# A change to a kernel

A Trainium2 kernel in raw Bass. Each change is traced through the code before it is run; then its result is given, and at the end why.

## The inputs

From the reference program:

~~~python
D_MODEL = 2048
BATCH = 1
SEQ = 256
DEPTH = 1
N_MIXERS = 2
N_META = 16
CONV_WIDTH = 31
HEAD_DIM = 64
N_HEADS = D_MODEL // HEAD_DIM
N_KV_HEADS = N_HEADS // 8
GROUP = N_HEADS // N_KV_HEADS
WINDOW = 128
BLOCK = 128
N_BUCKETS = 32
MAX_DISTANCE = 128
D_FF = ((8 * D_MODEL + 3 * 256 - 1) // (3 * 256)) * 256
QKV_WIDTH = (N_HEADS + 2 * N_KV_HEADS) * HEAD_DIM
RMS_EPS = 1e-6
LN_EPS = 1e-5
NEG_INF = -1e30
CHUNK = 64
CONV_WIDTH_2 = 1024
CONV_K = 3
SGU_WIDTH = 1024
SGU_HEADS = 8
SGU_HEAD_DIM = SGU_WIDTH // SGU_HEADS
SGU_BLOCK = 128
N_BRANCH = 2
IN_COLS = 3 * CONV_WIDTH_2 + 2 * SGU_WIDTH + N_BRANCH * D_MODEL
N_GROUPS = 4
EXPERTS_PER_GROUP = 4
N_EXPERTS = N_GROUPS * EXPERTS_PER_GROUP
TOP_K_INNER = 2
D_EXPERT = D_MODEL // 4
EPS = 1e-6
_drawn_inputs = setup_inputs
def setup_inputs(seed=0):
    out = dict(first_inputs(seed))
    for name, value in second_inputs(seed + 1).items():
        if name != "x":
            out[name + "_2"] = value
    return out
def setup_inputs(seed=0):
    import zlib
    import numpy as np
    out = dict(_drawn_inputs(seed))
    spreads = {}
    factors = {'norm_ffn_post': 3.191,
     'norm_mix_g_2': 3.529,
     'sgu_ln_g_2': 8.0,
     'sgu_ln_b_2': 29.941,
     'sgu_b_s_2': 6.987,
     'norm_ffn_g_2': 4.716,
     'b_router_group_2': 4.571,
     'b_router_expert_2': 64.0,
     'norm_final_g_2': 7.892}
    for name, (base, spread) in spreads.items():
        noise = np.random.default_rng([zlib.crc32(name.encode()), seed]).standard_normal(out[name].shape)
        drawn = base * np.exp(spread * noise) if base else spread * noise
        out[name] = jnp.asarray(drawn.astype(out[name].dtype))
    for name, factor in factors.items():
        out[name] = (out[name] * factor).astype(out[name].dtype)
    return out
~~~

## The kernel

This version passes the check below. Parts that the changes do not touch are left out, as marked.

~~~python
from contextlib import ExitStack, contextmanager
import concourse.bass as bass
from concourse import mybir
ALU = mybir.AluOpType
ACT = mybir.ActivationFunctionType
AX_X = mybir.AxisListType.X
F32 = mybir.dt.float32
F32R = mybir.dt.float32r
BF16 = mybir.dt.bfloat16
I32 = mybir.dt.int32
P = 128
PANEL = 2048
RING = 4
BANK = 512
ds = bass.ds
class Tally:
    def __init__(self, sem):
        self.sem, self.base, self.k = sem, 0, 0
    def mark(self, instruction):
        instruction.then_inc(self.sem, 1)
        self.k += 1
    def wait(self, eng, back=0):
        eng.wait_ge(self.sem, self.base + (self.k - back))
@contextmanager
def rounds(eng, count, *counted):
    before = [t.k for t, _ in counted]
    assert all(isinstance(t.base, int) and t.base == 0 for t, _ in counted)
    with eng.Fori(0, count) as i:
        for t, per in counted:
            t.base = i * per
        yield i
    for (t, per), k in zip(counted, before):
        assert t.k == k + per, (t.k - k, per)
        t.base, t.k = 0, k + per * count
# ... lines 35 to 41 left out
):
    D = x.shape[2]
    T = x.shape[1]
    META = meta_tokens.shape[0]
    TM = META + T
# ... lines 47 to 51 left out
    TAPS = conv_w_dw.shape[1]
# ... lines 53 to 57 left out
    HEADS = sgu_w_s_2.shape[1]
    SBLK = sgu_w_s_2.shape[2]
    HALF = SBLK // 2
    GROUPS = w_router_group_2.shape[2]
    EXPERTS = w_exp_gate_2.shape[1]
# ... lines 63 to 68 left out
    assert T == 2 * P and D == PANEL and SW == HEADS * P and SBLK == P and PAD >= 0 and CW == SW
    A = 0
    B = A + 2 * KT
    C = B + KT
# ... lines 73 to 75 left out
    BG = CH + 2 * CT
    U = BG + CT
    GT = U + CT
    UP = GT + 2 * KT
    G = UP + 2 * CT
    MOE = G + KT
# ... lines 82 to 88 stand in the diff
    F_END = F_UP + 4 * CT
    ctx = ExitStack()
    with ctx:
        arena_at = -(-nc.sbuf_base // 32) * 32
        def sb(name, shape, dt=F32):
            return ctx.enter_context(nc.sbuf_tensor(name, shape, dt))
        def sem(name):
            return ctx.enter_context(nc.semaphore(name))
        BIG = FT * T
        big = sb("big", [P, BIG])
# ... lines 99 to 106 left out
        tmp = sb("tmp", [P, TOK, D])
        gB = sb("gB", [P, D])
        act = sb("act", [P, 2, 2, T], F32R)
        vT = sb("vT", [P, 6, P])
        ident = sb("ident", [P, P])
        ones = sb("ones", [P, P])
        wsT = sb("wsT", [P, HEADS, P])
        bsB = sb("bsB", [P, HEADS, P])
        wr = sb("wr", [P, KT, GROUPS + EXPERTS])
        wk = sb("wk", [P, 7 * T])
        st = sb("st", [P, 96])
        sti = sb("sti", [P, 2], I32)
        brow = sb("brow", [P, GROUPS + EXPERTS])
        zrow = sb("zrow", [1, BANK], BF16)
        ps = ctx.enter_context(nc.psum_tensor("ps", [P, 8, BANK], F32))
# ... lines 122 to 127 left out
        cv = big[:, conv_at:conv_at + KT * T].rearrange("p (k c) -> p k c", k=KT)
        stage_at = conv_at + KT * T
        vst = big[:, stage_at:stage_at + 6 * P].rearrange("p (r c) -> p r c", r=6)
        wst = big[:, stage_at + 6 * P:stage_at + 6 * P + HEADS * P].rearrange("p (r c) -> p r c", r=HEADS)
# ... lines 132 to 140 left out
        xs = wk[:, 2 * T:5 * T].rearrange("p (s c) -> p s c", s=3)
# ... lines 142 to 153 left out
        tok_rows = tmp[:, 0, :]
        gsl = tmp[:, 1, 0:DE]
        hid = tmp[:, 1, DE:2 * DE]
        V_PRE, V_BIN, V_BDW, V_LG, V_LB, V_FPRE, V_MIX2 = 0, 16, 48, 64, 80, 96, 112
        V_DW = P
        V_CW2 = 5 * P
# ... lines 160 to 175 stand in the diff
        RS2, BIAS2 = 52, 54
        rsB = (tmp[:, 0, 0:T], big[:, pext_at + 2 * (T + 2):pext_at + 2 * (T + 2) + T])
        rs_d = tmp[:, 1, 0:T].rearrange("p (t c) -> p t c", t=TOK)
        assert pext_at + 2 * (T + 2) + T <= BIG
        usq_scr = big[:, 0:8 * BANK].rearrange("p (b c) -> p b c", b=8)
        x_d = tmp[:, 0, 0:T].rearrange("p (t c) -> p t c", t=TOK)
        meta_d = tmp[0:META, 0, T:T + META]
        FIRST_ROWS, FIRST_TURN = (4, 5, 6, 7), (3, 1, 2, 4)
        OHG = TOK * (GROUPS + EXPERTS) + 2 + 2 * 4 * TOK
# ... lines 185 to 195 left out
        bs_in = sem("bs_in")
        wr_in = sem("wr_in")
        gain_in = sem("gain_in")
# ... lines 199 to 203 left out
        ws_ready = sem("ws_ready")
# ... lines 205 to 209 left out
        turned = sem("turned")
# ... lines 211 to 217 left out
        prod_ready = sem("prod_ready")
        pool_conv = sem("pool_conv")
        shift_sum = sem("shift_sum")
        shift_ready = sem("shift_ready")
        recentred = sem("recentred")
# ... lines 223 to 229 stand in the diff
        ln_var = sem("ln_var")
        conv_done = sem("conv_done")
        sums_done = sem("sums_done")
        z_ready = sem("z_ready")
        zs_ready = sem("zs_ready")
        u_ready = sem("u_ready")
# ... lines 236 to 258 left out
        bias_in = sem("bias_in")
# ... lines 260 to 312 left out
        dve_own = sem("dve_own")
# ... lines 314 to 319 left out
        def _(sp):
            def panel(n, s, src, rows, first=False):
                slot = s % RING
                if not first:
                    if isinstance(n, int) and n + s - RING < B:
                        sp.wait_ge(lo_pool, n + s - RING + 1)
                    else:
                        sp.wait_ge(lo_ready, n + (s - RING - B + 1))
# ... lines 328 to 349 left out
            sp.dma_start(wst, sgu_w_s_2[0].rearrange("h i j -> i h j")).then_inc(ws_in, 16)
# ... lines 351 to 360 left out
            sp.dma_start(wr[:, :, 0:GROUPS], w_router_group_2[0].rearrange("(k p) g -> p k g", p=P)).then_inc(wr_in, 16)
# ... lines 362 to 424 left out
            for half in range(2):
                at = half * (D // 2)
                for t, done in enumerate((fin_t0, fin_t1)):
                    sp.wait_ge(done, 2 * half + 2)
                    sp.dma_start(out[0, t * P:(t + 1) * P, at:at + D // 2], tmp[:, t, at:at + D // 2]).then_inc(out_done, 16)
            sp.wait_ge(out_done, 64)
        @block.gpsimd
        def _(pool):
            own = Tally(pool_own)
            own.mark(pool.memset(ident[:, :], 0.0))
            pool.memset(ones[:, :], 1.0).then_inc(ones_ready, 1)
            pool.memset(zrow[:, :], 0.0).then_inc(ones_ready, 1)
            own.wait(pool)
            pool.affine_select(out=ident[:, :], in_=ident[:, :], compare_op=ALU.not_equal, fill=1.0, base=0,
                               pattern=[[-1, P]], channel_multiplier=1).then_inc(ident_ready, 1)
# ... lines 440 to 446 stand in the diff
            def pair_of(g, back):
                if isinstance(g, int):
                    return cv[:, 2 * (g - back):2 * (g - back) + 2, :]
# ... lines 450 to 458 stand in the diff
                pool.wait_ge(shift_ready, 1)
# ... lines 460 to 518 stand in the diff
                pool.wait_ge(add_done, added)
                pool.wait_ge(hi_ready, n + s + 1)
                pool.tensor_tensor(wlo[:, s, :], raw[:, s, :], whi[:, s, :], ALU.subtract).then_inc(lo_pool, 1)
            lo(C, 0, 8)
            lo(C, 1, 8)
            pool.wait_ge(post_done, 8)
            pool.dma_start(gB[:, :], norm_ffn_post.to_broadcast([P, D])).then_inc(gain_in, 16)
            lo(ZV, 0, 16)
            lo(ZV, 1, 16)
            pool.wait_ge(post_done, 16)
            pool.dma_start(gB[:, 0:SW], sgu_ln_g_2.to_broadcast([P, SW])).then_inc(gain_in, 16)
            pool.dma_start(gB[:, SW:2 * SW], sgu_ln_b_2.to_broadcast([P, SW])).then_inc(gain_in, 16)
            pool.wait_ge(v_ready, 2)
            pool.dma_start(gB[:, :], norm_ffn_g_2.to_broadcast([P, D])).then_inc(gain_in, 16)
# ... lines 533 to 545 left out
            pool.wait_ge(gain_in, 96)
            for t in range(TOK):
                for c in range(NC):
                    pool.wait_ge(add_done, 16 + t * NC + c + 1)
                    pool.tensor_tensor(tmp[:, t, c * BANK:(c + 1) * BANK], h[:, t, c * BANK:(c + 1) * BANK],
                                       gB[:, c * BANK:(c + 1) * BANK], ALU.mult).then_inc(xn_ready, 1)
            pool.wait_ge(xn_ready, 8)
            pool.dma_start(gB[:, :], norm_final_g_2.rearrange("(a d) -> a d", a=1).to_broadcast([P, D])).then_inc(gain_in, 16)
            pool.wait_ge(gain_in, 112)
            for c in range(NC):
                pool.wait_ge(fin_added, 2 * c + 2)
                pool.tensor_tensor(tmp[:, 1, c * BANK:(c + 1) * BANK], h[:, 1, c * BANK:(c + 1) * BANK],
                                   gB[:, c * BANK:(c + 1) * BANK], ALU.mult).then_inc(fin_gained, 1)
        @block.scalar
        def _(a):
            own = Tally(act_own)
            fn = nc.scalar.activation
            def hi(n, s):
# ... lines 564 to 566 left out
                fn(whi[:, s % 2, :], raw[:, s % RING, :], ACT.Copy).then_inc(hi_ready, 1)
            def expert_hi(n, s):
                a.wait_ge(whi_used, n + (s - 1 - MOE))
                a.wait_ge(lo_ready, n + (s - 1 - B))
                a.wait_ge(raw_in[s % RING], n * 4 + (16 * (s // RING) + 16))
                fn(whi[:, s % 2, :], raw[:, s % RING, :], ACT.Copy).then_inc(hi_ready, 1)
            def root(src, dst, scale, eps):
                fn(dst, src, ACT.Sqrt, bias=eps, scale=scale).then_inc(root_ready, 1)
# ... lines 575 to 579 left out
            a.dma_start(gB[0:META, :], meta_tokens).then_inc(meta_in, 16)
# ... lines 581 to 593 left out
            for k in range(KT):
# ... lines 595 to 598 left out
                a.wait_ge(turned, k + 1)
                fn(xTA[:, k, 0:TM], ps[:, k % 4, 0:TM], ACT.Copy,
                   scale=vcol[:, V_PRE + k:V_PRE + k + 1]).then_inc(xhi_ready, 1)
            def pair_u(g, back, m, tap):
                if isinstance(g, int):
                    return uext[:, 2 * (g - back) + m, tap:tap + T]
                return uext[:, ds(g * 2 + (m - 2 * back), 1), tap:tap + T].rearrange("p a c -> p (a c)")
            def tap_col(g, back, m, tap):
                return vcol[:, ds(g * 2 + (V_DW + tap * KT + m - 2 * back), 1)]
            def pair_prod(g):
# ... lines 609 to 617 stand in the diff
                else:
                    a.wait_ge(pool_conv, g + (1 - back))
                if not (isinstance(g, int) and g - back == 0):
                    a.wait_ge(sq_added, g - back)
                x = cv[:, 2 * (g - back):2 * (g - back) + 2, :] if isinstance(g, int) else cv[:, ds(g * 2 - 2 * back, 2), :]
                fn(sq_buf.rearrange("p (m c) -> p m c", m=2), x, ACT.Square).then_inc(sq_ready, 1)
            def pair_bias(g):
                if isinstance(g, int) and g == 2:
                    a.wait_ge(shift_sum, 1)
                    fn(negK, ps[:, 0, 0:T], ACT.Copy, scale=-1.0 / (2 * P)).then_inc(shift_ready, 1)
                    a.wait_ge(shift_ready, 1)
                else:
                    a.wait_ge(biasK_read, g - 2)
                for m in range(2):
                    fn(biasK[:, m, :], negK, ACT.Identity, bias=vcol[:, ds(g * 2 + (V_BDW + m), 1)]).then_inc(biasK_ready, 1)
# ... lines 633 to 645 left out
            def diagonals(first, count):
                for i in range(first, first + count):
                    m, q = divmod(i, PE_LAST)
                    fn(diag[:, i, :], ident[:, :], ACT.Copy,
                       scale=tap_col(PAIRS, 1, m, TAPS - PE_LAST + q)).then_inc(diag_ready, 1)
            a_group(0)
            a_group(1, (nothing, nothing, lambda: pair_prod(1)))
            a_group(2, (nothing, nothing, lambda: pair_prod(2), lambda: pair_bias(2)))
            a_group(3, (nothing, lambda: pair_bias(3), lambda: pair_prod(3), lambda: pair_sq(3, 3)))
            def steady(g):
                return (lambda: pair_sq(g, 3), lambda: pair_bias(g), lambda: pair_prod(g))
# ... lines 657 to 685 stand in the diff
                a.wait_ge(conv_done, 2 * PAIRS - 1 + m)
                fn(sq_buf[:, m * T:(m + 1) * T], cv[:, 2 * PAIRS - 2 + m, :], ACT.Square).then_inc(sq_ready, 1)
            a.wait_ge(ln_var, 1)
            root(rstdb, rstdb, 1.0, st[:, LN_EPS_AT:LN_EPS_AT + 1])
            fn(st[:, WARM + 4:WARM + 5], st[:, EPS_AT:EPS_AT + 1], ACT.Sigmoid)
            def silu_tile(j, s):
                a.wait_ge(z_ready, j + (s + 1))
                a.wait_ge(u_ready, j + (s - 1 + 2))
                fn(sg[:, s % 2, :], xs[:, s % 2, :], ACT.Sigmoid).then_inc(zs_ready, 1)
            def split_act(src, step, s, panel, ready=None):
                if ready is not None:
                    a.wait_ge(ready[0], ready[1])
                if panel is not None:
                    a.wait_ge(mm_done, panel - 1)
                fn(act[:, s % 2, 0, :], src, ACT.Copy).then_inc(act_hi, 1)
            def tile_of(v, j, s):
# ... lines 702 to 713 stand in the diff
                        hi(j + B, s + 2)
                    if not (last and s >= 2):
                        split_act(xs[:, s % 2, :], S_B, s, None, (u_ready, j + (s + 3 + 2)))
                    if not last:
                        silu_tile(j, s + 4)
# ... lines 719 to 721 left out
            b_group(KT - 4, last=True)
# ... lines 723 to 736 left out
            def row_squares(q, t):
                a.wait_ge(add_done, 8 * q + NC * (t + 1))
                fn(tmp[:, t, :], h[:, t, :], ACT.Square, accum_out=st[:, SS + t:SS + t + 1]).then_inc(ssq_ready, 1)
# ... lines 740 to 743 left out
            def pre(ssq_at, added):
                for t in range(TOK):
                    a.wait_ge(add_done, added - 4 * (TOK - 1 - t))
                    fn(tmp[:, t, :], h[:, t, :], ACT.Square, accum_out=st[:, SS + t:SS + t + 1]).then_inc(ssq_ready, 1)
                    a.wait_ge(ssq_ready, ssq_at + t + 1)
                    root(st[:, SS + t:SS + t + 1], st[:, RT + t:RT + t + 1], 1.0 / D, st[:, EPS_AT:EPS_AT + 1])
            def turn(count, gain, bank, n, panels):
                for k in range(KT):
                    if k in panels:
                        hi(n, panels[k])
                    a.wait_ge(turned, KT * count + k + 1 + (k + 1) % 2)
                    b = bank + k // 2 % 4
                    fn(xT5[:, k, 0:T], ps[:, b, k % 2 * T:k % 2 * T + T], ACT.Copy,
                       scale=vcol[:, gain + k:gain + k + 1]).then_inc(xhi_ready, 1)
# ... lines 758 to 763 left out
            def half(f, s, bank):
                a.wait_ge(feat_free, f + (s + 4 - 1))
                fn(t1[:, s % 2, :], ps[:, bank, T:2 * T], ACT.Copy).then_inc(feat_half, 1)
            def c_group(g, first=False):
                for s in range(4):
# ... lines 769 to 772 left out
                    if s % 2:
                        a.wait_ge(feat_free, g * 4 + (F_C + s + 4))
                        a.wait_ge(hid_ready, g * 2 + (s // 2 + 2 - 1))
                        fn(sg[:, s // 2, :], xs[:, s // 2, :], ACT.Sigmoid).then_inc(sig_c, 1)
# ... lines 777 to 800 left out
            for b in range(4):
                fn(vscr[:, b * BANK:(b + 1) * BANK], ps[:, b, :], ACT.Square,
                   scale=st[:, RS2 + b // 2:RS2 + b // 2 + 1]).then_inc(vsq, 1)
# ... lines 804 to 822 left out
            with a.Fori(0, (CT) // 4) as r:
                j = r * 4
                for s in range(4):
# ... lines 826 to 830 left out
                    fn(sg[:, s % 2, :], xs[:, s % 2, :], ACT.Square).then_inc(usq, 1)
# ... lines 832 to 834 left out
            def gt_group(j, last=False):
                for s in range(4):
# ... lines 837 to 842 left out
                    fn(tile_of(tiles, j, s), xs[:, s % 2, :], ACT.Sigmoid).then_inc(gate_ready, 1)
# ... lines 844 to 847 left out
            for q in range(4):
# ... lines 849 to 852 left out
                fn(xT5[:, 4 * q:4 * q + 4, 0:T], src[:, k:k + 4, :], ACT.Copy).then_inc(pair_hi, 1)
# ... lines 854 to 862 left out
            for s in range(2):
                a.wait_ge(fused_done, 1)
                fn(act[:, s, 0, :], tiles[:, s, :], ACT.Copy).then_inc(act_hi, 1)
# ... lines 866 to 884 left out
            for c in range(NC):
# ... lines 886 to 891 left out
                fn(tiles[:, 4 * c:4 * c + 4, P:2 * P], ps[:, 4 + c, :].rearrange("p (k c) -> p k c", c=P), ACT.Copy).then_inc(tt_ready, 1)
            def token_hi(q):
                for t in range(TOK):
                    a.wait_ge(xn_ready, t * NC + q + 1)
                    a.wait_ge(rscale_ready, t + 1)
                    fn(tH[:, t, q * BANK:(q + 1) * BANK], tmp[:, t, q * BANK:(q + 1) * BANK], ACT.Copy,
                       scale=st[:, RS + t:RS + t + 1]).then_inc(thi_ready, 1)
            def gathered(count, q, bank=0):
                a.wait_ge(gath_done, count + (q + 1))
                fn(tok_rows[:, q * BANK:(q + 1) * BANK].rearrange("s (k p) -> s k p", p=P),
                   ps[:, bank, :].rearrange("s (p k) -> s k p", p=P), ACT.Copy).then_inc(rows_ready, 1)
            def gathered_hi(count, q, bank=None):
                b = 3 - 2 * (q % 2) if bank is None else bank
                a.wait_ge(rows_turned, count + (q + 1))
                fn(xg[:, 0, 4 * q:4 * q + 4, :].rearrange("p k c -> p (k c)"), ps[:, b, :], ACT.Copy).then_inc(xg_hi, 1)
            def turned_hi(count, dst):
                a.wait_ge(hid_turned, count)
                fn(dst[:, 0, :, :].rearrange("p k c -> p (k c)"), ps[:, 2, :], ACT.Copy).then_inc(hT_hi, 1)
            def result_hi(count=None):
                for c in range(NC):
# ... lines 912 to 915 left out
                    fn(yh[:, 0, c * BANK:(c + 1) * BANK], ps[:, 4 + c, :], ACT.Copy).then_inc(y_hi, 1)
# ... lines 917 to 919 left out
            def job_rest(jb, n):
                a.wait_ge(slot_done, jb + 1)
                fn(SelT, ps[:, 3, 0:2 * P].rearrange("p (t c) -> p t c", t=TOK), ACT.Copy).then_inc(selT_ready, 1)
                fn(st[:, SLOTW:SLOTW + PER], ps[:, 3, 2 * P:2 * P + PER], ACT.Copy).then_inc(selT_ready, 1)
# ... lines 924 to 1003 left out
            for c in range(NC):
                a.wait_ge(fin_gained, c + 1)
                tc = tmp[:, 1, c * BANK:(c + 1) * BANK]
                fn(tc, tc, ACT.Copy, scale=st[:, RS + 1:RS + 2]).then_inc(fin_t1, 1)
        @block.vector
        def _(v):
            own = Tally(dve_own)
            V = nc.vector
            def lo(n, s):
                v.wait_ge(hi_ready, n + (s + 1))
                V.tensor_tensor(wlo[:, s % 2, :], raw[:, s % RING, :], whi[:, s % 2, :], ALU.subtract).then_inc(lo_ready, 1)
# ... lines 1015 to 1028 left out
            V.tensor_tensor(tmp[0:META, 1, :], gB[0:META, :], gB[0:META, :], ALU.mult).then_inc(meta_sq, 1)
            v.wait_ge(meta_sq, 1)
            V.reduce_sum(st[0:META, SS + 2:SS + 3], tmp[0:META, 1, :], AX_X).then_inc(meta_sq, 1)
# ... lines 1032 to 1036 left out
            V.tensor_scalar(meta_d, ident[0:META, 0:META], st[0:META, RS + 2:RS + 3], None, ALU.mult).then_inc(scale_ready, 1)
            for t in range(TOK):
                V.tensor_scalar(x_d[:, t, :], ident[:, :], st[:, RS + t:RS + t + 1], None, ALU.mult).then_inc(scale_ready, 1)
# ... lines 1040 to 1049 left out
            def glu(g, m):
                v.wait_ge(sig_a, g * 2 + (m + 1))
                V.scalar_tensor_tensor(out=uext[:, ds(g * 2 + m, 1), PAD:EXT].rearrange("p a c -> p (a c)"),
                                       in0=ps[:, 4 + 2 * m, 0:TM], scalar=vcol[:, ds(g * 2 + (V_BIN + m), 1)],
                                       in1=sgA[:, m, :], op0=ALU.add, op1=ALU.mult).then_inc(glu_done, 1)
            def conv_pair(g, b, taps, shifted=True, last=False):
                dsts = [cv[:, ds(g * 2 + (2 * b + m), 1), :].rearrange("p a c -> p (a c)") for m in range(2)]
                accs = [ps[:, 1, m * T:(m + 1) * T] for m in range(2)]
                for tap in range(taps):
                    if tap == TAPS // 2 and not last:
                        glu(g + (b + 1), 0)
                    for m in range(2):
                        src = uext[:, ds(g * 2 + (2 * b + m), 1), tap:tap + T].rearrange("p a c -> p (a c)")
                        w = vcol[:, ds(g * 2 + (2 * b + V_DW + tap * KT + m), 1)]
                        if tap == 0:
                            if not (isinstance(g, int) and g + b == 0):
                                v.wait_ge(conv_done, g * 2 + (2 * b + m - 1))
                            v.wait_ge(glu_done, g * 2 + (2 * b + m + 1 + 2))
                            if shifted:
                                v.wait_ge(biasK_ready, g * 2 + (2 * b - 4 + m + 1))
                                ins = V.scalar_tensor_tensor(out=accs[m], in0=src, scalar=w, in1=biasK[:, m, :], op0=ALU.mult, op1=ALU.add)
                            else:
                                ins = V.tensor_scalar(accs[m], src, w, vcol[:, ds(g * 2 + (2 * b + V_BDW + m), 1)], ALU.mult, ALU.add)
                        else:
                            final = tap == taps - 1 and not last
                            own.wait(v, 0 if final and m else 1)
                            if final:
                                V.scalar_tensor_tensor(out=dsts[m], in0=src, scalar=w, in1=accs[m], op0=ALU.mult, op1=ALU.add).then_inc(conv_done, 1)
# ... lines 1078 to 1084 stand in the diff
                else:
# ... lines 1086 to 1102 stand in the diff
            own.mark(V.tensor_scalar(meanb, ps[:, 7, 0:T], 1.0 / D, None, ALU.mult))
            own.wait(v)
            own.mark(V.tensor_tensor(xs[:, 2, :], meanb, meanb, ALU.mult))
            own.wait(v)
            V.scalar_tensor_tensor(out=rstdb, in0=ps[:, 7, T:2 * T], scalar=1.0 / D, in1=xs[:, 2, :],
                                   op0=ALU.mult, op1=ALU.subtract).then_inc(ln_var, 1)
            def norm_mean(j, s):
                t = xs[:, s % 2, :]
                if not (isinstance(j, int) and j + s < 2):
                    v.wait_ge(act_lo, j + (s - 1))
                own.mark(V.tensor_tensor(t, tile_of(cv, j, s), meanb, ALU.subtract))
            def norm_tile(j, s, centred=False):
                t = xs[:, s % 2, :]
                if not centred:
                    norm_mean(j, s)
                own.wait(v)
                own.mark(V.tensor_tensor(t, t, rstdb, ALU.mult))
                own.wait(v)
                gcol = vcol[:, ds(j + (V_LG + s), 1)]
                bcol = vcol[:, ds(j + (V_LB + s), 1)]
                V.tensor_scalar(t, t, gcol, bcol, ALU.mult, ALU.add).then_inc(z_ready, 1)
# ... lines 1124 to 1126 left out
            own.mark(V.reciprocal(rstdb, rstdb))
            own.wait(v)
            v.sem_inc(u_ready, 2)
            def silu_tile(j, s):
                v.wait_ge(zs_ready, j + (s + 1))
                t = xs[:, s % 2, :]
                V.tensor_tensor(t, t, sg[:, s % 2, :], ALU.mult).then_inc(u_ready, 1)
# ... lines 1134 to 1146 stand in the diff
                        split_act(xs[:, s % 2, :], s, j + (S_B + s + 3))
                    if not last:
                        norm_tile(j, s + 4)
                    if not (last and s >= 2):
                        lo(j + B, s + 2)
                    if not last:
                        silu_tile(j, s + 4)
            v.wait_ge(ws_ready, 2)
            V.memset(wsT[HALF:P, :, 0:HALF], 0.0).then_inc(ws_ready, 1)
            with rounds(v, (KT - 4) // 4, (own, 8)) as r:
                b_group(r * 4)
            b_group(KT - 4, last=True)
            def post(q, gain):
                def gained(b):
                    v.wait_ge(ssq_ready, 2 + 10 * q + b + 1)
                    t, c = divmod(b, NC)
                    V.tensor_tensor(tmp[:, t, c * BANK:(c + 1) * BANK], ps[:, b, :],
                                    gB[:, c * BANK:(c + 1) * BANK], ALU.mult).then_inc(post_done, 1)
                def added(t):
# ... lines 1166 to 1169 left out
                    for c in range(NC):
                        hc = h[:, t, c * BANK:(c + 1) * BANK]
                        V.scalar_tensor_tensor(out=hc, in0=tmp[:, t, c * BANK:(c + 1) * BANK], scalar=st[:, RS + t:RS + t + 1],
                                               in1=hc, op0=ALU.mult, op1=ALU.add).then_inc(add_done, 1)
                v.wait_ge(gain_in, gain)
# ... lines 1175 to 1184 left out
            def row_scales(q):
# ... lines 1186 to 1192 left out
                for t in range(TOK):
                    V.tensor_scalar(rs_d[:, t, :], ident[:, :], st[:, RS2 + t:RS2 + t + 1], None, ALU.mult).then_inc(rs_diag, 1)
# ... lines 1195 to 1200 left out
            def pre(ssq_at, root_at, gain=None):
                for t in range(TOK):
# ... lines 1203 to 1206 left out
                    if gain is None:
                        V.tensor_scalar(tmp[:, t, :], h[:, t, :], st[:, RS + t:RS + t + 1], None, ALU.mult).then_inc(xn_ready, 1)
                    else:
                        v.wait_ge(gain_in, gain)
                        V.scalar_tensor_tensor(out=tmp[:, t, :], in0=h[:, t, :], scalar=st[:, RS + t:RS + t + 1],
                                               in1=gB[:, :], op0=ALU.mult, op1=ALU.mult).then_inc(xn_ready, 1)
# ... lines 1213 to 1239 left out
            def c_group(g, first=False):
                for s in range(4):
# ... lines 1242 to 1246 left out
                    if s % 2:
# ... lines 1248 to 1251 left out
                        V.tensor_tensor(tile_of(tiles, g * 2, s // 2), sg[:, s // 2, :], xs[:, 2, :], ALU.mult).then_inc(hid_ready, 1)
# ... lines 1253 to 1298 left out
            def v_gain(t):
                v.wait_ge(gain_in, 80)
                own.mark(V.scalar_tensor_tensor(out=vbuf[:, t, :], in0=vbuf[:, t, :], scalar=st[:, MV + 2 * t:MV + 2 * t + 1],
                                                in1=gB[:, 0:SW], op0=ALU.subtract, op1=ALU.mult))
            def v_bias(t):
# ... lines 1304 to 1306 left out
                V.scalar_tensor_tensor(out=vbuf[:, t, :], in0=vbuf[:, t, :], scalar=st[:, RS + t:RS + t + 1],
                                       in1=gB[:, SW:2 * SW], op0=ALU.mult, op1=ALU.add).then_inc(v_ready, 1)
# ... lines 1309 to 1344 left out
            v.wait_ge(bs_in, 16)
            for b in range(4):
                V.tensor_tensor(vmb[:, b * BANK:(b + 1) * BANK].rearrange("p (h n i) -> p h n i", h=2, n=TOK),
                                ps[:, b, :].rearrange("p (h n i) -> p h n i", h=2, n=TOK),
                                bsB[:, 2 * b:2 * b + 2, :].rearrange("p h (a i) -> p h a i", a=1).to_broadcast([P, 2, TOK, P]),
                                ALU.add).then_inc(vm_ready, 1)
            v.sem_inc(ut_ready, 2)
            own.wait(v)
            with rounds(v, CT // 4, (own, 8)) as r:
                for s in range(4):
# ... lines 1355 to 1362 left out
                    V.tensor_tensor(t, t, xs[:, s % 2, :], ALU.mult).then_inc(uarg, 1)
                    v.wait_ge(usig, r * 4 + (s + 1))
                    V.tensor_tensor(tile_of(tiles, r * 4 + UT, s), t, xs[:, s % 2, :], ALU.mult).then_inc(ut_ready, 1)
# ... lines 1366 to 1419 left out
            def row_add(t, c):
# ... lines 1421 to 1425 left out
                V.tensor_tensor(hc, hc, ps[:, t * NC + c, :], ALU.add).then_inc(add_done, 1)
# ... lines 1427 to 1500 left out
            v.wait_ge(bias_in, 32)
# ... lines 1502 to 1508 left out
            V.tensor_tensor(dg, lg[:, :, 0:GROUPS], bc(mx, 4), ALU.subtract).then_inc(r_shift, 1)
# ... lines 1510 to 1568 left out
            def take(t, count, chunks=range(NC), bank=4):
                for c in chunks:
                    v.wait_ge(scat_done, count + (NC * t + c + 1))
                    hc = h[:, t, c * BANK:(c + 1) * BANK]
                    V.tensor_tensor(hc, hc, ps[:, bank + c, :], ALU.add).then_inc(add_done, 1)
# ... lines 1574 to 1576 left out
            def hidden(n, last, weight, count):
                v.wait_ge(mm_done, n + last)
# ... lines 1579 to 1662 left out
            for c in range(NC):
                for t in range(TOK):
                    v.wait_ge(fin_scat, 2 * c + t + 1)
                    hc = h[:, t, c * BANK:(c + 1) * BANK]
                    V.tensor_tensor(hc, hc, ps[:, 4 * (1 - t) + c, :], ALU.add).then_inc(fin_added, 1)
# ... lines 1668 to 1676 left out
            v.wait_ge(gain_in, 112)
# ... lines 1678 to 1682 left out
        def _(pe):
            mm = nc.tensor.matmul
            tr = nc.tensor.transpose
# ... lines 1686 to 1692 left out
            tr(ps[:, 7, 0:P], vst[:, 0, :], ident[:, :]).then_inc(vec_turned, 1)
# ... lines 1694 to 1708 left out
            for k in range(KT):
# ... lines 1710 to 1717 left out
                i.then_inc(turned, 1)
# ... lines 1719 to 1742 left out
            def open_bank(bank, width=BANK):
                return mm(ps[:, bank, 0:width], zrow[:, 0:P], zrow[:, 0:width], start=True, stop=True)
# ... lines 1745 to 1759 left out
            def shift_sums():
                pe.wait_ge(pool_conv, 1)
                for m in range(2):
                    i = mm(ps[:, 0, 0:T], ones[:, :], cv[:, m, :], start=(m == 0), stop=(m == 1))
                i.then_inc(shift_sum, 1)
            a_group(0, first=True)
            a_group(1)
            a_group(2, between=shift_sums)
            with pe.Fori(3, PAIRS) as g:
                a_group(g)
# ... lines 1770 to 1778 stand in the diff
                    pe.wait_ge(diag_ready, m * PE_LAST + q + 1)
                    i = mm(ps[:, 2 + m, 0:T], diag[:, m * PE_LAST + q, :], uext[:, 2 * PAIRS - 2 + m, tap:tap + T],
                           start=(q == 0), stop=(q == PE_LAST - 1))
                i.then_inc(pe_taps, 1)
            def bias_bank(bank):
                c = bank % NC
# ... lines 1785 to 1799 stand in the diff
                column_sum(0, cv[:, 2 * PAIRS - 2 + m, :])
            bias_bank(1)
            for m in range(2):
                pe.wait_ge(sq_ready, PAIRS + m)
                i = column_sum(1, sq_buf[:, m * T:(m + 1) * T])
            i.then_inc(sums_done, 1)
# ... lines 1806 to 1812 stand in the diff
                pe.wait_ge(hi_ready, n + (s + 1))
                pe.wait_ge(act_hi, step)
                def all_banks(part, w):
                    for t in range(TOK):
                        for c in range(NC):
# ... lines 1818 to 1823 left out
                pe.wait_ge(lo_ready, n + (s + 1 - B))
                all_banks(0, wlo).then_inc(mm_done, 1)
            def last_row_pair(n, step, between=None):
# ... lines 1827 to 1831 left out
                for s in (2, 3):
# ... lines 1833 to 1837 left out
                    pe.wait_ge(lo_ready, n + (s + 1 - B))
# ... lines 1839 to 1861 left out
            def turn_rows_of(q, i, bank, halves=range(TOK)):
# ... lines 1863 to 1867 left out
                if 1 in halves:
                    ins.then_inc(turned, 2)
# ... lines 1870 to 1878 left out
            def feature_panel(n, s, f, bank, k0=0, count=KT, part=0, width=P, arrival=None):
# ... lines 1880 to 1887 left out
                if part == 0:
                    pe.wait_ge(lo_ready, n + (s + 1 - B))
# ... lines 1890 to 1943 left out
            for q in range(8):
# ... lines 1945 to 1967 left out
                else:
                    pe.wait_ge(lo_ready, ZV + q + 1 - B)
# ... lines 1970 to 1976 left out
            pe.wait_ge(ws_ready, 3)
# ... lines 1978 to 2060 left out
            def in_panel(n, s, q, bank):
# ... lines 2062 to 2067 left out
                pe.wait_ge(lo_ready, n + (s + 1 - B))
# ... lines 2069 to 2075 left out
            def down_panel(n, s, r, src):
# ... lines 2077 to 2084 left out
                pe.wait_ge(lo_ready, n + (s + 1 - B))
# ... lines 2086 to 2240 left out
~~~

## The check

Each version is built for the chip and then run in the instruction-level simulator with its race detector on. The run must end, and the outputs must be finite and agree with the reference within bounds. A version can fail by a data race, a semaphore race, a deadlock, NaN or inf, wrong values, a read of memory that it has not written, or a refusal by the build. The simulator fills memory that was never written with NaN and refuses most reads of bytes that still belong to an earlier tile. The race detector takes semaphore waits and drains, with what follows from them, as order. Queue order serves between TensorE's matmuls and transposes, except in the row-tile case below; on another engine it does not order a compute instruction's write after an earlier compute instruction's read, whatever the distance. It also counts as data races, when nothing orders them, two engines on one PSUM bank and 32-partition quadrant, reads included; two matmuls from different row tiles of one tiling mode into one bank and quadrant; and two Pool instructions in which different Q7 cores both read or both write the same 16 partitions, the cores being counted from each operand's start partition. A wait on an engine's compute instruction covers its earlier compute instructions. Most reads of SBUF or PSUM bytes last written under another tensor's name are refused, padding included.

## Change 1, to the kernel above

~~~diff
--- before.py
+++ after.py
@@ -82,7 +82,7 @@
     JOB = 3 * PER * ET
     S_B, S_D, S_G = 0, KT, KT + FT
     PAIRS = KT // 2
-    POOL_LAST, PE_LAST = 4, 12
+    POOL_LAST, PE_LAST = 5, 9
     DVE_LAST = TAPS - POOL_LAST - PE_LAST
     F_C, F_E = 0, 2 * FT
     F_UP = F_E + (UP - CH)
@@ -160,16 +160,16 @@
         V_FG2 = V_CW2 + 3 * CT
         vcol = vT[:, :, :].rearrange("p r c -> p (r c)")
         diag = tmp[:, :, :].rearrange("p t (k c) -> p (t k) c", c=P)
-        sum_acc = tmp[:, 1, 2 * BANK:3 * BANK]
         sq_acc = tmp[:, 1, 3 * BANK:4 * BANK]
         assert 2 * PE_LAST * P <= D + 2 * BANK
-        biasK = big[:, stage_at:stage_at + 2 * T].rearrange("p (m c) -> p m c", m=2)
+        biasK = ps[:, 0, 0:2 * T].rearrange("p (m c) -> p m c", m=2)
         sq_at = stage_at + 6 * P + HEADS * P
         sq_buf = big[:, sq_at:sq_at + 2 * T]
         negK = big[:, sq_at + 2 * T:sq_at + 3 * T]
         assert sq_at + 3 * T <= BIG
         wst_flat = big[:, stage_at + 6 * P:stage_at + 6 * P + HEADS * P]
-        prods = [wk[:, 2 * TM:2 * TM + 2 * T], wk[:, 2 * TM + 2 * T:2 * TM + 4 * T], wst_flat[:, 0:2 * T], wst_flat[:, 2 * T:4 * T]]
+        prods = [wk[:, 2 * TM:2 * TM + 2 * T], wk[:, 2 * TM + 2 * T:2 * TM + 4 * T]]
+        last_prods = [big[:, stage_at:stage_at + 2 * T], wst_flat[:, 0:2 * T], wst_flat[:, 2 * T:4 * T]] + prods
         assert 2 * TM + 4 * T <= 7 * T
         SSQ, SS, RT, RS, MV, BN, SLOTW = 0, 8, 12, 16, 20, 24, 48
         EPS_AT, LN_EPS_AT, WARM = 88, 89, 90
@@ -223,7 +223,8 @@
         biasK_ready = sem("biasK_ready")
         biasK_read = sem("biasK_read")
         sq_ready = sem("sq_ready")
-        sum_added = sem("sum_added")
+        prod_added = sem("prod_added")
+        acc_clear = sem("acc_clear")
         sq_added = sem("sq_added")
         last_prod = sem("last_prod")
         last_pool = sem("last_pool")
@@ -440,7 +441,7 @@
             pool.wait_ge(ssq_ready, 2)
             pool.memset(uext[:, :, 0:PAD], 0.0).then_inc(pad_ready, 1)
             pool.wait_ge(meta_sq, 2)
-            pool.memset(tmp[:, 1, 2 * BANK:4 * BANK], 0.0).then_inc(sum_added, 1)
+            pool.memset(sq_acc, 0.0).then_inc(acc_clear, 1)
             def panel_lo(g, s):
                 pool.wait_ge(hi_ready, g * 4 + (s + 1))
                 pool.tensor_tensor(wlo[:, s % 2, :], raw[:, s, :], whi[:, s % 2, :], ALU.subtract).then_inc(lo_pool, 1)
@@ -450,9 +451,12 @@
                 return cv[:, ds(g * 2 - 2 * back, 2), :]
             def pair3(x):
                 return x.rearrange("p (m c) -> p m c", m=2)
+            def join_prods(g, back):
+                pool.wait_ge(prod_ready, g * 4 + (4 - 4 * back))
+                pool.tensor_tensor(prods[0], prods[0], prods[1], ALU.add).then_inc(prod_added, 1)
             def add_prod(g, back):
                 pool.wait_ge(conv_done, g * 2 + (2 - 2 * back))
-                pool.wait_ge(prod_ready, g * 2 + (2 - 2 * back))
+                pool.wait_ge(prod_added, g + (1 - back))
                 x = pair_of(g, back)
                 pool.tensor_tensor(x, x, pair3(prods[0]), ALU.add).then_inc(pool_conv, 1)
             def recentre(p):
@@ -460,59 +464,57 @@
                 pool.wait_ge(pool_conv, p + 1)
                 x = pair_of(p, 0)
                 pool.tensor_tensor(x, x, negK.rearrange("p (a c) -> p a c", a=1).to_broadcast([P, 2, T]), ALU.add).then_inc(recentred, 1)
-            def add_sum(g, back):
-                pool.wait_ge(sum_added, g + (1 - back))
-                if isinstance(g, int) and g - back < 2:
-                    pool.wait_ge(recentred, g - back + 1)
-                else:
-                    pool.wait_ge(pool_conv, g + (1 - back))
-                pool.tensor_tensor(pair3(sum_acc), pair3(sum_acc), pair_of(g, back), ALU.add).then_inc(sum_added, 1)
             def add_sq(g, back):
                 pool.wait_ge(sq_ready, g + (1 - back))
-                if not (isinstance(g, int) and g - back == 0):
+                if isinstance(g, int) and g - back == 0:
+                    pool.wait_ge(acc_clear, 1)
+                else:
                     pool.wait_ge(sq_added, g - back)
                 pool.tensor_tensor(sq_acc, sq_acc, sq_buf, ALU.add).then_inc(sq_added, 1)
             for g in range(2):
                 for s in range(4):
                     panel_lo(g, s)
+            pool.dma_start(bsB[:, :, :].rearrange("p h i -> p (h i)"),
+                           sgu_b_s_2.rearrange("l h i -> l (h i)").to_broadcast([P, HEADS * SBLK])).then_inc(bs_in, 16)
+            pool.dma_start(brow[:, 0:GROUPS], b_router_group_2.to_broadcast([P, GROUPS])).then_inc(bias_in, 16)
+            pool.dma_start(brow[:, GROUPS:GROUPS + EXPERTS], b_router_expert_2.to_broadcast([P, EXPERTS])).then_inc(bias_in, 16)
+            pool.wait_ge(turned, 16)
+            pool.dma_start(gB[0:1, :], conv_b_out).then_inc(gain_in, 16)
             panel_lo(2, 0)
             panel_lo(2, 1)
+            join_prods(2, 2)
             add_prod(2, 2)
             panel_lo(2, 2)
             panel_lo(2, 3)
             panel_lo(3, 0)
+            join_prods(3, 2)
             add_prod(3, 2)
             panel_lo(3, 1)
             recentre(0)
             panel_lo(3, 2)
             recentre(1)
             panel_lo(3, 3)
-            add_sum(3, 3)
             add_sq(3, 3)
             with pool.Fori(4, PAIRS) as g:
                 panel_lo(g, 0)
+                join_prods(g, 2)
+                panel_lo(g, 1)
                 add_prod(g, 2)
-                panel_lo(g, 1)
-                add_sum(g, 3)
                 panel_lo(g, 2)
                 add_sq(g, 3)
                 panel_lo(g, 3)
-            add_sum(PAIRS, 3)
-            add_sq(PAIRS, 3)
-            add_prod(PAIRS, 2)
-            add_sum(PAIRS, 2)
-            add_sq(PAIRS, 2)
-            for i in range(1, POOL_LAST):
+            def join_last(i):
                 pool.wait_ge(last_prod, 2 * i + 2)
                 if i > 1:
                     pool.wait_ge(last_pool, i - 1)
-                pool.tensor_tensor(prods[0], prods[0], prods[i], ALU.add).then_inc(last_pool, 1)
-            pool.dma_start(bsB[:, :, :].rearrange("p h i -> p (h i)"),
-                           sgu_b_s_2.rearrange("l h i -> l (h i)").to_broadcast([P, HEADS * SBLK])).then_inc(bs_in, 16)
-            pool.dma_start(brow[:, 0:GROUPS], b_router_group_2.to_broadcast([P, GROUPS])).then_inc(bias_in, 16)
-            pool.dma_start(brow[:, GROUPS:GROUPS + EXPERTS], b_router_expert_2.to_broadcast([P, EXPERTS])).then_inc(bias_in, 16)
-            pool.wait_ge(turned, 16)
-            pool.dma_start(gB[0:1, :], conv_b_out).then_inc(gain_in, 16)
+                pool.tensor_tensor(last_prods[0], last_prods[0], last_prods[i], ALU.add).then_inc(last_pool, 1)
+            join_prods(PAIRS, 2)
+            add_sq(PAIRS, 3)
+            add_prod(PAIRS, 2)
+            join_last(1)
+            add_sq(PAIRS, 2)
+            for i in range(2, POOL_LAST):
+                join_last(i)
             pool.wait_ge(open_done, 1)
             pool.dma_start(gB[:, :], norm_mix_post.to_broadcast([P, D])).then_inc(gain_in, 16)
             def lo(n, s, added):
@@ -609,9 +611,10 @@
                 if not (isinstance(g, int) and g == 1):
                     a.wait_ge(pool_conv, g - 1)
                 a.wait_ge(glu_done, g * 2 + 2)
-                for m in range(2):
-                    fn(prods[0][:, m * T:(m + 1) * T], pair_u(g, 1, m, TAPS - 1), ACT.Copy,
-                       scale=tap_col(g, 1, m, TAPS - 1)).then_inc(prod_ready, 1)
+                for i in range(2):
+                    for m in range(2):
+                        fn(prods[i][:, m * T:(m + 1) * T], pair_u(g, 1, m, TAPS - 2 + i), ACT.Copy,
+                           scale=tap_col(g, 1, m, TAPS - 2 + i)).then_inc(prod_ready, 1)
             def pair_sq(g, back):
                 if isinstance(g, int) and g - back < 2:
                     a.wait_ge(recentred, g - back + 1)
@@ -657,29 +660,30 @@
             with a.Fori(4, PAIRS - 1) as g:
                 a_group(g, steady(g))
             g = PAIRS - 1
-            per = 2 * PE_LAST // 4
+            parts = [2 * PE_LAST * i // 4 for i in range(5)]
             def last_tasks(s):
                 def task():
                     for extra in steady(g)[s:s + 1]:
                         extra()
                     if s < 3:
-                        diagonals(s * per, per)
+                        diagonals(parts[s], parts[s + 1] - parts[s])
                 return task
             a_group(g, tuple(last_tasks(s) for s in range(4)))
-            diagonals(3 * per, per)
+            diagonals(parts[3], parts[4] - parts[3])
             pair_sq(PAIRS, 3)
             for i in range(POOL_LAST):
-                if i == 0:
+                if i == 3:
                     a.wait_ge(pool_conv, PAIRS - 1)
-                if i == 2:
+                if i == 1:
                     a.wait_ge(ws_turned, 1)
                     for b in range(2):
-                        fn(wsT[:, 4 * b:4 * b + 4, :].rearrange("p h i -> p (h i)"), ps[:, 4 * b, :], ACT.Copy).then_inc(ws_ready, 1)
+                        fn(wsT[:, 4 * b:4 * b + 4, :].rearrange("p h i -> p (h i)"), ps[:, 4 + b, :], ACT.Copy).then_inc(ws_ready, 1)
                 for m in range(2):
                     a.wait_ge(glu_done, PAIRS * 2 + m + 1)
-                    fn(prods[i][:, m * T:(m + 1) * T], pair_u(PAIRS, 1, m, DVE_LAST + i), ACT.Copy,
+                    fn(last_prods[i][:, m * T:(m + 1) * T], pair_u(PAIRS, 1, m, DVE_LAST + i), ACT.Copy,
                        scale=tap_col(PAIRS, 1, m, DVE_LAST + i)).then_inc(last_prod, 1)
-            pair_sq(PAIRS, 2)
+                if i == 2:
+                    pair_sq(PAIRS, 2)
             warm(3)
             a.wait_ge(sq_added, PAIRS - 1)
             for m in range(2):
@@ -702,12 +706,11 @@
                 if isinstance(j, int):
                     return v[:, j + s, :]
                 return v[:, ds(j + s, 1), :].rearrange("p a c -> p (a c)")
-            for s in range(4):
-                if s < 2:
-                    silu_tile(0, s)
-                if s >= 2:
-                    split_act(xs[:, s % 2, :], S_B, s - 2, B + s - 2, (u_ready, s - 1 + 2))
-                    silu_tile(0, s)
+            for s in range(2):
+                silu_tile(0, s)
+                split_act(xs[:, s, :], S_B, s, B + s, (u_ready, s + 1 + 2))
+            for s in (2, 3):
+                silu_tile(0, s)
             def b_group(j, last=False):
                 for s in range(4):
                     if not (last and s >= 2):
@@ -1078,7 +1081,7 @@
                                 continue
                             ins = V.scalar_tensor_tensor(out=accs[m], in0=src, scalar=w, in1=accs[m], op0=ALU.mult, op1=ALU.add)
                         own.mark(ins)
-                    if tap == 2 and shifted and not last:
+                    if tap == 2 and shifted:
                         v.sem_inc(biasK_read, 1)
                 if not last:
                     glu(g + (b + 1), 1)
@@ -1086,17 +1089,17 @@
                     own.wait(v)
                     v.wait_ge(last_pool, POOL_LAST - 1)
                     for m in range(2):
-                        own.mark(V.tensor_tensor(dsts[m], accs[m], prods[0][:, m * T:(m + 1) * T], ALU.add))
+                        own.mark(V.tensor_tensor(dsts[m], accs[m], last_prods[0][:, m * T:(m + 1) * T], ALU.add))
                     for m in range(2):
                         own.wait(v, 1 - m)
                         v.wait_ge(pe_taps, m + 1)
                         V.tensor_tensor(dsts[m], dsts[m], ps[:, 2 + m, 0:T], ALU.add).then_inc(conv_done, 1)
             glu(0, 0)
             glu(0, 1)
-            conv_pair(0, 0, TAPS - 1, shifted=False)
-            conv_pair(0, 1, TAPS - 1, shifted=False)
-            with rounds(v, PAIRS - 3, (own, 2 * (TAPS - 2))) as g:
-                conv_pair(g, 2, TAPS - 1)
+            conv_pair(0, 0, TAPS - 2, shifted=False)
+            conv_pair(0, 1, TAPS - 2, shifted=False)
+            with rounds(v, PAIRS - 3, (own, 2 * (TAPS - 3))) as g:
+                conv_pair(g, 2, TAPS - 2)
             conv_pair(0, PAIRS - 1, DVE_LAST, last=True)
             lo(B, 0)
             v.wait_ge(sums_done, 1)
@@ -1134,13 +1137,15 @@
             def split_act(src, s, count):
                 v.wait_ge(act_hi, count)
                 V.tensor_tensor(act[:, s % 2, 1, :], src, act[:, s % 2, 0, :], ALU.subtract).then_inc(act_lo, 1)
-            for s in range(4):
-                if s >= 2:
-                    split_act(xs[:, s % 2, :], s, S_B + s - 1)
-                norm_tile(0, s, centred=s < 2)
+            for s in range(2):
+                norm_tile(0, s, centred=True)
+            for s in range(2):
                 silu_tile(0, s)
-                if s == 1:
-                    lo(B, 1)
+                split_act(xs[:, s, :], s, S_B + s + 1)
+            lo(B, 1)
+            for s in (2, 3):
+                norm_tile(0, s)
+                silu_tile(0, s)
             def b_group(j, last=False):
                 for s in range(4):
                     if not (last and s >= 2):
@@ -1770,9 +1775,9 @@
             pe.wait_ge(ws_in, 16)
             pe.wait_ge(glu_done, 2 * PAIRS + 1)
             for hd in range(HEADS):
-                t = tr(ps[:, hd // 4 * 4, (hd % 4) * P:(hd % 4 + 1) * P], wst[:, hd, :], ident[:, :])
+                t = tr(ps[:, 4 + hd // 4, (hd % 4) * P:(hd % 4 + 1) * P], wst[:, hd, :], ident[:, :])
             t.then_inc(ws_turned, 1)
-            for m in range(2):
+            def last_taps(m):
                 pe.wait_ge(glu_done, 2 * PAIRS + m + 1)
                 for q in range(PE_LAST):
                     tap = TAPS - PE_LAST + q
@@ -1785,15 +1790,21 @@
                 return mm(ps[:, bank, :], ones[0:1, :], gB[0:1, c * BANK:(c + 1) * BANK], start=True, stop=True)
             def column_sum(half, src):
                 return mm(ps[:, 7, half * T:(half + 1) * T], ones[:, :], src, start=False, stop=True, skip_group_check=True)
+            last_taps(0)
+            last_taps(1)
+            open_bank(7)
+            pe.wait_ge(recentred, 2)
+            for p in range(PAIRS - 1):
+                pe.wait_ge(pool_conv, p + 1)
+                for m in range(2):
+                    column_sum(0, cv[:, 2 * p + m, :])
             pe.wait_ge(gain_in, 16)
             pe.wait_ge(ws_ready, 2)
+            pe.wait_ge(biasK_read, PAIRS - 2)
             for bank in (0, 4, 5, 6):
                 bias_bank(bank)
-            open_bank(7)
-            pe.wait_ge(sum_added, PAIRS)
             pe.wait_ge(sq_added, PAIRS - 1)
             for m in range(2):
-                column_sum(0, sum_acc[:, m * T:(m + 1) * T])
                 column_sum(1, sq_acc[:, m * T:(m + 1) * T])
             for m in range(2):
                 pe.wait_ge(conv_done, 2 * PAIRS - 1 + m)
@@ -1806,7 +1817,7 @@
             bias_bank(2)
             bias_bank(3)
             pe.wait_ge(ln_var, 1)
-            for _ in range(14):
+            for _ in range(8):
                 mm(ps[:, 7, 0:P], ones[:, :], ones[:, :], start=True, stop=True)
             bias_bank(7).then_inc(open_done, 1)
             def row_panel(n, s, step):
~~~

### Trace

1. The diff, in order.
 - POOL_LAST goes 4→5 and PE_LAST 12→9. DVE_LAST = 31-5-9 = 17.
 - `sum_acc` is removed. `biasK` moves from `big` to PSUM bank 0. `prods` shrinks to two, and `last_prods` has five buffers.
 - Semaphore `sum_added` is replaced by `prod_added` and `acc_clear`.
 - Pool: clears only `sq_acc`, gains `join_prods`, drops `add_sum`, issues four DMAs earlier, and has a new tail order.
 - ScalarE: two products per pair (taps 29 and 30), uneven diagonal parts, wsT read from banks 4 and 5, and a new silu/split order.
 - VectorE: 29 taps per pair, `biasK_read` also for the last pair, and a new order of the first z tiles.
 - TensorE: ws transposes to banks 4 and 5, column sums straight from `cv`, bias banks later, 8 warming matmuls.

2. Product counts, with PAIRS = 8. `pair_prod(g)` runs for g=1..7 and adds 4 each time, 28 in all. `join_prods(g, 2)` waits `prod_ready` at 4g-4: g=2 gives 4, g=5 gives 16, g=8 gives 28. Join g is number g-1, and `add_prod(g,2)` waits `prod_added` g-1. `pair_prod(g)` waits `pool_conv` g-1 before overwriting, which covers both the join (read of prods[1]) and the add (read of prods[0]) of pair g-2. The in-place join follows ScalarE's rewrite through `prod_ready`, so no Pool access rests on queue order. The counts close.

3. Do the taps cover 0..30 once? VectorE runs 0..28 with `TAPS - 2`, and ScalarE runs 29 and 30. The last pair has VectorE 0..16, ScalarE 17..21 (`DVE_LAST + i`), and TensorE `TAPS - PE_LAST + q` = 22..30. Own marks per round: taps 0..27, two each, 56 = 2*(31-3). The assertion in `rounds` holds. At the final tap with m=0, `own.wait(v, 1)` covers tap 27 of m=0.

4. biasK in bank 0: operands. ScalarE writes fp32 to PSUM, which is legal. VectorE reads in0 from `uext` in SBUF and in1 from PSUM, so there is one PSUM tensor input, within the rule of the Trainium skill's page "PSUM — Partial Sum Buffer". Bank 0 holds 2*256 fp32 = 512, exactly one bank.

5. Bank 0: overwriting. `pair_bias(3)` waits `biasK_read` 1, raised at tap 2 of pair 2. Before that `sem_inc`, tap 2 of m=1 has waited through tap 1 of m=1, so both tap-0 reads have ended. Pair p raises the count to p-1. The removed `not last` lets pair 7 raise it to 6, and TensorE waits `biasK_read, PAIRS - 2` = 6 before `bias_bank(0)`. For g=2, the shift sum is copied out and `shift_ready` waited before the bank is overwritten.

6. Bank 0: could VectorE read biasK[:,0] while ScalarE writes biasK[:,1]? VectorE's tap 0 of m=0 waits only the first of the pair's two `biasK_ready` increments, and both halves now share a bank. However, conv pair p starts after `glu(p,1)`, which waited `sig_a` 2p+2. If that sigmoid follows `pair_bias(p)` on ScalarE, the wait covers both writes. For g≥3, bias is task 1 of the group, ahead of the sigmoid for panel 3's result. For g=2 it is task 3. The body of `a_group` is left out. The fourth share of diagonals sits after `a_group` rather than in task 3, which suggests that tasks run before the last sigmoid. This order is not closed by a printed line.

7. ws transposes. TensorE writes banks 4 and 5 after `glu_done` 17, which is glu(7,0) given the offset of 2 in these counts. Bank 4 was read by that glu, which also waited its sigmoid; bank 5 is presumably the sigmoid's source. ScalarE reads 4+b, and the bias banks wait `ws_ready` 2. Both sides agree on the layout.

8. Last products. last_prods[0] is the old biasK place, last held by `vst`, whose transposes precede the groups. Items 1 and 2 lie in `wst`, and the i=1 wait on `ws_turned` protects both. Items 3 and 4 are prods[0] and prods[1], and the i=3 wait on `pool_conv` 7 protects both. `join_last(i)` waits 2i+2 products and the preceding join. Four joins make `last_pool` 4 = POOL_LAST-1, for which VectorE waits.

9. Is there a cycle in the tail? Pool: join_prods(8), add_sq of pair 5, add_prod(8), join_last(1), add_sq of pair 6, joins 2..4. ScalarE: pair_sq of pair 5, products 0, 1, 2, pair_sq of pair 6, products 3, 4. join_last(1) needs products 0 and 1; add_sq of pair 6 needs the square after product 2, which needs `sq_added` 6 and `pool_conv` 7, both already raised in Pool order. Product 1 needs `ws_turned`, for which TensorE needs only glu and the DMA. TensorE issues `last_taps` before any wait on `pool_conv`. Diagonals: parts 0,4,9,13,18, so 18 increments for a last wait of 9+8+1 = 18. No cycle.

10. Column sums. `open_bank(7)` follows `last_taps(1)`, which waits glu_done 18, so bank 7's old reader has ended. TensorE waits `recentred` 2 and then `pool_conv` 1..7, so pairs 0 and 1 are read after recentring and the others after the product add. Pair 7 is summed after `conv_done`. Each pair counts once in half 0, accumulating on a bank opened with zeros. Squares: `sq_added` reaches 7, and pair 7's come from `sq_buf`.

11. sq_acc. The memset raises `acc_clear`, and the first add waits for it. No printed user of `sum_added` remains. The diagonals take 2304 columns of `tmp`, ending below sq_acc at 3584.

12. Early DMAs. gB row 0 waits `turned` 16 (TensorE's reads of the meta tokens), and `meta_sq` 2 has already been waited. The transposes come before the groups, so no cycle arises. The next `gain_in` DMA follows `open_done`, behind TensorE's wait for 16. bsB and brow keep their semaphores.

13. Reordered z tiles. ScalarE: silu 0, split 0 (u_ready 3), silu 1, split 1 (u_ready 4), silu 2, silu 3. VectorE: norms 0 and 1, silu 0 raises 3, split waits act_hi 1, silu 1 raises 4, split waits act_hi 2, lo(B,1), then tiles 2 and 3. `norm_mean(0,2)` waits act_lo 1 and `norm_mean(0,3)` waits 2 before overwriting xs. ScalarE's silu 2 waits u_ready 3, so sg[0] is free. The entry state of b_group (u_ready 6, two splits) is that of the old order. `split_act` asks mm_done 31 and 32, group-A panels only.

14. wk space. prods[1] spans columns 1056..1568 and is now live during the groups. The printed overlap is `xs`, written after the last pair, past `last_pool`. Some names of wk are left out.

15. Weighing: counts, buffers and the tail order all close. The riskiest new access is VectorE's read of biasK[:,0] in bank 0 beside ScalarE's write of the other half. It is closed by `v.wait_ge(sig_a, g * 2 + (m + 1))` in glu(p,1), provided the sigmoid follows the tasks, as the diagonal placement suggests. A pass is forecast, with a bank race as the main alternative.

Verdict before the run: it passes the check (chance of passing: 73 in 100).

### Result

The version failed with a data race.

~~~text
PsumBankConflict: PSUM bank conflict (core 0): DVE READ(ps) and the earlier Activation WRITE(ps) both use PSUM bank 0, partitions 0-31, and nothing orders them: the earlier instruction is Activation instruction #59 and engine DVE is only synchronized with Activation instructions through #58.
Prior Instruction I-1385 : ACT Activation out=[dt.float32@ps_set+256:[[4096, 128], [1, 256]]] in=[dt.float32@big_set+11008:[[11264, 128], [1, 256]], dt.float32@vT_set+53:[[768, 128], [1, 1]], 1, 0] func=ActivationFunctionType.Identity  update:S[biasK_ready]++1
Current Instruction I-3701 : DVE TensorScalarPtr out=[dt.float32@ps_set+512:[[4096, 128], [1, 256]]] in=[dt.float32@big_set:R[DVE_tmp_3708][[11264, 128], [1, 256]], dt.float32@vT_set:R[DVE_tmp_3714][[768, 128], [1, 1]], dt.float32@ps_set:[[4096, 128], [1, 256]]] op0=AluOpType.mult reverse0=False op1=AluOpType.add reverse1=False apply_transpose=False is_tensor_scalar_addr=False is_scalar_tensor_tensor=True is_tensor_tensor_scan=False negate_second_output=False  update:S[dve_own]++1
~~~

## Trying a fix

Step 6 found this fault. Activation #59 is pair 2's m=1 bias write: column 53 is V_BDW 48+4+1, output ps+256. DVE, holding only through #58, reads `biasK[:, 0, :]`. Tap 0 must wait for both increments; its `biasK_ready` line serves every pair.

~~~diff
--- before.py
+++ after.py
@@ -1070,5 +1070,5 @@
                             v.wait_ge(glu_done, g * 2 + (2 * b + m + 1 + 2))
                             if shifted:
-                                v.wait_ge(biasK_ready, g * 2 + (2 * b - 4 + m + 1))
+                                v.wait_ge(biasK_ready, g * 2 + (2 * b - 4 + 2))
                                 ins = V.scalar_tensor_tensor(out=accs[m], in0=src, scalar=w, in1=biasK[:, m, :], op0=ALU.mult, op1=ALU.add)
                             else:
~~~

Pair 2 now waits for 2 and pair 7 for 12, which six pairs of bias writes supply. Neither half is read while ScalarE writes the bank. The second write follows the first with no wait between them, and m=1 already needed it, so no cycle is added. The reverse direction is held by `biasK_read`. The remaining risk is a later fault that this stop hid, in the tail or the reordered z tiles. Chance of passing: 86 in 100.

The patched version passed the check.

The run confirms the one-line patch in the simulator; the patched version was not run on a chip. It cures the fault: both bias writes are ordered before the first read. It gives up the overlap of half 0's tap 0 with ScalarE's write of half 1. A single increment in `pair_bias` could serve too, with its counts changed. "serves every pair" is too wide: pairs 0 and 1 pass `shifted=False`.

## Why change 1 failed

The check's rule is by PSUM bank and quadrant, so disjoint halves still conflict. Before the change they were separate SBUF bytes, for which one increment per half was enough. The Trainium skill's page "PSUM — Partial Sum Buffer" reports `PSUM_COLLISION` on trn2 for a ScalarE write beside a VectorE read even at disjoint columns, so an actual overlap is an error on a chip too. This kernel on a chip: not run.

The trace in hindsight. Step 6 found the exact pair of accesses and then let it go. It supposed that the `sig_a` wait in `glu(p,1)` covered both bias writes, inferring from where the fourth share of diagonals sits that the last sigmoid follows all tasks. The message refutes this for pair 2: VectorE had passed `glu(2, 1)` and its wait for `sig_a` 6, yet the second bias write was still unordered.

The printed code gave the warning. `a_group(2, (nothing, nothing, lambda: pair_prod(2), lambda: pair_bias(2)))` puts the bias in the last place, unlike pair 3 onward, where it is in the second. The printed wait that names these writes, `v.wait_ge(biasK_ready, g * 2 + (2 * b - 4 + m + 1))`, asks for 1 of 2 before the first read. Step 4 had already counted both halves into one full bank.

Step 15 repeated the conditional closure for the access that it called the riskiest. Step 5's account of the opposite direction, reads before the next overwrite, holds, and the patched version relies on it.

To carry over. When a double-half buffer moves from SBUF into one PSUM bank, check that each read of one half is ordered, by whichever wait, before or after every write that another engine makes to the same bank and quadrant, the other half included. Check a first pair separately where its task order differs from the steady one.
